# A change to a kernel

A Trainium2 kernel in raw Bass. Each change is traced through the code before it is run; then its result is given, and at the end why.

## The inputs

From the reference program:

~~~python
D_MODEL = 1024
BATCH = 1
SEQ = 256
DEPTH = 2
PLE_DIM = 256
N_EVEN = (DEPTH + 1) // 2
N_ODD = DEPTH // 2
SSD_HEADS = 16
SSD_HEAD_DIM = 64
SSD_INNER = SSD_HEADS * SSD_HEAD_DIM
SSD_GROUPS = 2
SSD_HPG = SSD_HEADS // SSD_GROUPS
SSD_STATE = 128
SSD_CONV = 4
SSD_CHUNK = 128
SSD_XBC = SSD_INNER + 2 * SSD_GROUPS * SSD_STATE
SC_DIM = 1024
SC_CONV = 3
MIX_IN = SSD_INNER + SSD_XBC + SSD_HEADS + 3 * SC_DIM
MIX_OUT = SSD_INNER + SC_DIM
ATTN_HEADS = 16
ATTN_KV_HEADS = 4
ATTN_GROUP = ATTN_HEADS // ATTN_KV_HEADS
ATTN_HEAD_DIM = 64
WINDOW = 128
ATTN_BLOCK = 128
QKV_DIM = (ATTN_HEADS + 2 * ATTN_KV_HEADS) * ATTN_HEAD_DIM
D_FF = ((8 * D_MODEL + 3 * 256 - 1) // (3 * 256)) * 256
ALPHA = (2 * DEPTH) ** 0.25
BETA = (8 * DEPTH) ** -0.25
LN_EPS = 1e-5
RMS_EPS = 1e-5
DEPTH_2 = 1
CHUNK = 64
D_MIX = D_MODEL
HEAD_DIM = 64
D_RWKV = D_MIX // 2
D_SB = D_MIX - D_RWKV
H_RWKV = D_RWKV // HEAD_DIM
H_SB = D_SB // HEAD_DIM
DECAY_LORA = 64
ICLR_LORA = 64
VRES_LORA = 32
def setup_inputs(seed=0):
    out = dict(first_inputs(seed))
    for name, value in second_inputs(seed + 1).items():
        if name != "x":
            out[name + "_2"] = value
    for name, value in third_inputs(seed + 2).items():
        if name != "x":
            out[name + "_3"] = value
    return out
def setup_inputs(seed=0):
    import zlib
    import numpy as np
    out = dict(_drawn_inputs(seed))
    spreads = {}
    factors = {'ssd_conv_b': 6.449,
     'ssd_d': 3.119,
     'ssd_norm_w': 8.0,
     'b_qkv': 5.614,
     'attn_sinks': 8.0,
     'b_o': 3.273,
     'b_ple_gate': 6.59,
     'norm1_g_2': 5.566,
     'norm2_g_2': 18.833,
     'decay_up_2': 4.528,
     'iclr_a0_2': 7.187,
     'k_k_2': 53.048,
     'k_a_2': 3.154,
     'lnx_w_2': 64.0,
     'lnx_b_2': 64.0,
     'q_norm_g_2': 33.081,
     'k_norm_g_2': 45.304,
     'sb_out_g_2': 54.048,
     'router_b_2': 53.896,
     'exp_b1_2': 41.088,
     'exp_b2_2': 64.0,
     'b_ada_3': 4.96,
     'g_pre_3': 3.423,
     'g_post_3': 37.76,
     'g_q_lat_3': 24.439,
     'g_kv_lat_3': 16.622,
     'b_merge_3': 64.0}
    for name, (base, spread) in spreads.items():
        noise = np.random.default_rng([zlib.crc32(name.encode()), seed]).standard_normal(out[name].shape)
        drawn = base * np.exp(spread * noise) if base else spread * noise
        out[name] = jnp.asarray(drawn.astype(out[name].dtype))
    for name, factor in factors.items():
        out[name] = (out[name] * factor).astype(out[name].dtype)
    return out
~~~

## The kernel

This version passes the check below. Parts that the changes do not touch are left out, as marked.

~~~python
import numpy as np
from contextlib import ExitStack
import concourse.bass as bass
from concourse import mybir
F32 = mybir.dt.float32
I32 = mybir.dt.int32
BF16 = mybir.dt.bfloat16
U32 = mybir.dt.uint32
ALU = mybir.AluOpType
ACT = mybir.ActivationFunctionType
AX = mybir.AxisListType.X
P = 128
TOK = 256
NB = TOK // P
D = 1024
DT = D // P
DEPTH = 2
PANEL = 256
# ... lines 19 to 29 left out
HD = 64
# ... lines 31 to 36 left out
RMS_EPS = 1e-6
# ... lines 38 to 55 left out
    at, out = 0, {}
# ... lines 57 to 75 left out
        half = width // 2
# ... lines 77 to 93 left out
    return np.concatenate([np.asarray(m[n], np.float32).reshape(P, w) for n, w in MATRICES], axis=1)
# ... lines 95 to 109 left out
class Signal:
    def __init__(self, sem):
        self.sem, self.base, self.raised = sem, 0, 0
    def at(self, n):
        return self.base + n
# ... lines 115 to 119 left out
    def close(self, n):
        self.base += n
class Core:
    def __init__(self, nc, a, ctx):
# ... lines 124 to 130 left out
        self.ps = ctx.enter_context(nc.psum_tensor("ps", [P, 8, 512], F32))
        self.panel_loaded = [self.counter(f"panel_loaded{s}") for s in range(RING)]
        self.panel_used = self.counter("panel_used")
        self.first_done = self.counter("first_tile_done")
        self.act_evac = self.counter("act_evac")
        self.dve_evac = self.counter("dve_evac")
        self.const_loaded = self.counter("const_loaded")
        self.chain = {e: self.counter(f"{e}_chain") for e in ("pe", "act", "dve", "pool")}
        self.sem_a, self.sem_b, self.sem_c, self.sem_d, self.sem_e = (
            self.counter(n) for n in ("stage_in", "stage_mid", "stage_exp", "stage_mul", "stage_out"))
        self.sem_f, self.sem_g, self.sem_h = self.counter("stage_aux"), self.counter("stage_aux2"), self.counter("stage_end")
        self.shared = [self.counter(f"layer_signal{i}") for i in range(64)]
        self.junk = self.sb("junk", [P, 1])
        self.rstd, self.gain = self.sb("norm_rstd", [P, TOK]), self.sb("norm_gain", [P, DT])
# ... lines 145 to 150 left out
    def sb(self, name, shape, dt=F32):
        return self.ctx.enter_context(self.nc.sbuf_tensor(name, shape, dt))
# ... lines 153 to 155 left out
        at, n = self.v_at[name]
        return self.vec[0:parts, at + i:at + i + 1]
    def vs(self, name):
        at, n = self.v_at[name]
        return self.vec[:, at:at + n]
    def m(self, name, i=0, w=None):
        at, n = self.m_at[name]
        w = w or min(n, P)
        return self.mat[:, at + i * w:at + i * w + w]
    def load_table(self, act, func):
        act.activation(self.junk[:, :], self.v("junk"), func)
    def block(self):
        return self.nc.Block(no_gpsimd_drain=True)
    def link(self, which, eng):
        sig = self.chain[which]
        def link(ins):
            sig.base += 1
            ins.then_inc(sig.sem, 1)
            eng.wait_ge(sig.sem, sig.base)
        return link
def next_panel(core, pe):
    i = core.turn
    slot = core.slot_of(i)
# ... lines 179 to 181 left out
def issue_panels(core, sp, upto):
    while core.issued < min(upto, len(core.stream)):
        i = core.issued
        name, j, k0, kn = core.stream[i]
        slot = core.slot_of(i)
# ... lines 187 to 191 left out
class NormTail:
    def __init__(self, core, out, src, gain, shift):
        self.core, self.out, self.src, self.gain, self.shift_of = core, out, src, gain, shift
        self.scaled, self.ready = core.sem_g, core.sem_h
    def sums(self, pe):
# ... lines 197 to 199 left out
    def root(self, dve):
        pass
    def scale(self, dve):
# ... lines 203 to 205 left out
    def shift(self, act):
# ... lines 207 to 209 left out
    def wait(self, pe, k):
        pe.wait_ge(self.ready.sem, self.ready.at(k + 1))
    def close(self):
        self.scaled.close(DT)
        self.ready.close(DT)
# ... lines 215 to 223 left out
class Woven:
    def __init__(self, programs):
        self.waiting = [[program, 0] for program in programs]
        self.slot = 0
# ... lines 228 to 233 left out
        while any(entry[1] is not None for entry in self.waiting):
            self.advance()
class Weave:
    def __init__(self, pe=(), act=(), dve=(), pool=()):
# ... lines 238 to 244 stand in the diff
    sources, hooks = {p[0]: p[1] for p in parts}, {p[0]: p[2] for p in parts if len(p) > 2}
    mine = []
    i = core.used
    while i < len(core.stream) and (core.stream[i][0] in sources or core.stream[i][0].startswith("ada")):
# ... lines 249 to 252 left out
    kt = {n: max([core.stream[i][2] + core.stream[i][3] for i in own if core.stream[i][0] == n]) for n in sources}
# ... lines 254 to 267 left out
    bank_of, reused, user = {}, {}, {}
# ... lines 269 to 274 left out
        which, n = order[i]
        eng.wait_ge(evac[which].sem, evac[which].at(n))
    core.wait_tile = wait_tile
    def wait_product(eng, i):
        n = unit_of[last_panel[i // 2]]
        if i % 2 == 0:
            eng.wait_ge(core.first_done.sem, core.first_done.at(n + 1))
        else:
            eng.wait_ge(core.panel_used.sem, core.panel_used.at(last_panel[i // 2] + 1))
    core.wait_product = wait_product
    core.bank_of_tile = lambda i: bank_of[unit_of[last_panel[i // 2]], i % 2]
    def wait_bank(pe, n, c):
        if reused[n, c] is not None:
            n, c = reused[n, c]
            q, i = units[n]
            if fast[q]:
                pe.wait_ge(seven.combined.sem, seven.combined.at(fast_panels.index(i) + 1))
            else:
                wait_tile(pe, 2 * q + c)
    with core.block() as block:
# ... lines 295 to 300 left out
        def _(pe):
# ... lines 302 to 304 left out
            for i in own:
                panel, j, k0, kn = core.stream[i]
                turn, w = next_panel(core, pe)
                assert turn == i, (turn, i)
                last = k0 + kn == kt[panel]
# ... lines 310 to 312 left out
                if fast[q]:
                    half, f = kn // 2, fast_panels.index(i)
                    for product in seven.ORDER:
# ... lines 316 to 319 left out
                        seven.wait(pe, product, f, panel, j, k0)
# ... lines 321 to 343 left out
                for c in range(0 if fast[q] or both else 2):
# ... lines 345 to 347 left out
                    if raw is not None and t < raw.COUNT:
                        for m, k in enumerate(raw.ORDER):
                            raw.before(pe, t, m)
                            mm = pe.matmul(core.ps[:, bank_of[n, c], 0:raw.WIDTH], w[:, k * PANEL + c * P:k * PANEL + c * P + P], raw.moving(k),
                                           start=(m == 0), stop=(m == DT - 1))
                    for k in range(kn if raw is None or t >= raw.COUNT else 0):
                        if raw is not None and t == raw.COUNT:
                            raw.wait(pe, k)
                        if source is not None and i == mine[0] and c == 0:
# ... lines 357 to 364 stand in the diff
                        mm.then_inc(core.first_done.sem, 1)
                    if last:
                        woven.advance()
            woven.rest()
            assert core.turn > mine[-1]
        def evacuations(eng, which):
# ... lines 371 to 374 left out
            for i, (e, take, after) in enumerate(tiles):
                q, c = i // 2, i % 2
                n = unit_of[last_panel[q]]
                if fast[q] and c == 0:
                    for panel in [panel for panel in own if pair_of[panel] == q]:
# ... lines 380 to 390 left out
                        eng.wait_ge(core.panel_used.sem, core.panel_used.at(panel + 1))
# ... lines 392 to 394 left out
                if e == which:
                    if fast[q]:
                        f = fast_panels.index(last_panel[q])
                        eng.wait_ge(seven.combined.sem, seven.combined.at(f + 1))
                        part = seven.tile(f, c)
                    else:
                        wait_product(eng, i)
                        part = core.ps[:, bank_of[n, c], 0:TOK]
                    take(eng, part).then_inc(evac[which].sem, 1)
# ... lines 404 to 438 left out
    core.used = mine[-1] + 1
# ... lines 440 to 446 left out
class SevenProducts:
# ... lines 448 to 453 left out
    def __init__(self, core, s, parts, signals):
        def sb(name, shape):
            return s.enter_context(core.nc.sbuf_tensor("seven_" + name, shape, F32))
        self.core, self.names, self.groups = core, tuple(parts), {}
        self.first_pair, self.moving_of, self.keepers = {}, {}, {}
        self.only = {}
# ... lines 460 to 466 left out
        self.stage, self.part = sb("stage", [P, 2, 2 * TOK]), sb("part", [P, 3 * P])
        self.second = sb("second", [P, P])
        self.summed, self.turned, self.copied, self.combined = signals
# ... lines 470 to 473 left out
    def wait(self, pe, product, f, name, j, k0):
        if product in self.SUMMED:
            pe.wait_ge(self.summed.sem, self.summed.at(4 * f + self.SUMMED[product]))
        if product in self.TURNED and j == self.first_pair[name]:
            pe.wait_ge(self.turned.sem, self.turned.at(4 * self.groups[name, k0] + self.TURNED[product]))
# ... lines 479 to 482 left out
        at = tile[0] * PANEL + tile[1] * P
# ... lines 484 to 489 left out
    def sums(self, pool, f, i, fast_panels):
        core, summed = self.core, self.summed
        slot, kn = core.slot_of(i), core.stream[i][3]
# ... lines 493 to 520 left out
    def combine_first(self, dve, link, n, one):
        part = self.part
# ... lines 523 to 529 left out
    def keep(self, dve, link, n, panel):
        name, j, k0, _ = panel
        dve.wait_ge(self.combined.sem, self.combined.at(n + 1))
        link(self.keepers[name](dve, j, k0, self.stage[:, n % 2, :].rearrange("p (t n) -> p t n", n=TOK)))
    def close(self, panels):
        self.summed.close(4 * panels)
        self.turned.close(4 * len(self.groups))
        self.copied.close(panels)
        self.combined.close(panels)
# ... lines 539 to 542 left out
        slot = 0
# ... lines 544 to 547 left out
def bcast(ap, shape):
    return ap.to_broadcast(shape)
def copy_tiles(core, dst, eng="act", func=None, bias=None, scale=1.0):
    def take(m):
        if eng == "dve":
            return lambda e, ps: e.tensor_copy(dst(m), ps)
        if bias is None:
            return lambda e, ps: e.activation(dst(m), ps, func or ACT.Copy, scale=scale)
        return lambda e, ps: e.activation(dst(m), ps, func or ACT.Identity, bias=bias(m), scale=scale)
    return take
class Loaded:
    def __init__(self, sig):
        self.sig = sig
    def wait(self, pe, k):
        if k == 0:
            pe.wait_ge(self.sig.sem, self.sig.at(16))
    def sums(self, pe):
# ... lines 565 to 567 left out
    def shift(self, act):
        pass
    def root(self, dve):
        pass
    def scale(self, dve):
        pass
    def close(self):
        pass
class RmsNorm(NormTail):
    def __init__(self, core, out, g, scale, shift):
        gs = core.gain
        super().__init__(core, out, core.x, lambda k: gs[:, k:k + 1], lambda k: shift[:, k:k + 1])
        self.g, self.one_less = g, scale
        self.squared, self.var, self.rooted, self.summed, self.inverse = core.sem_a, core.sem_b, core.sem_c, core.sem_d, core.sem_e
    def sums(self, pe):
        core = self.core
# ... lines 584 to 588 left out
        core = self.core
# ... lines 590 to 595 left out
        core = self.core
# ... lines 597 to 602 left out
    def close(self):
        super().close()
        self.squared.close(DT)
        for sig in (self.var, self.rooted, self.summed, self.inverse):
            sig.close(1)
def ssd_layer(core, run, s):
    nc, ps = core.nc, core.ps
    ident = core.m("ident")
    def sb(name, shape):
        return s.enter_context(nc.sbuf_tensor(name, shape, F32))
# ... lines 613 to 618 left out
    parts, part_of = (s.enter_context(nc.sbuf_tensor(name, [3 * 32, w], BF16)) for name, w in (("acs_parts", TOK), ("acs_select", 32)))
# ... lines 620 to 622 left out
    xd, sq, rstd = xbc, z, seg
# ... lines 624 to 630 left out
    def conv(link, dve, dst, src, w, n, bias=None):
# ... lines 632 to 639 left out
    tiles = []
    for t in range(XBC_T):
        def take(e, p_, t=t):
            if t >= 2:
                e.wait_ge(conv_done.sem, conv_done.at(t - 1))
            return e.activation(xbp[:, t % 2, 4:4 + TOK], p_, ACT.Copy)
# ... lines 646 to 651 left out
        def take(e, p_, t=t):
            e.wait_ge(core.act_evac.sem, core.act_evac.at(C0 + t + 1))
            return e.tensor_tensor(scp[:, t, 4:4 + TOK], scp[:, t, 4:4 + TOK], p_, ALU.mult)
        def after(e, link, wait_tile, t=t):
# ... lines 656 to 659 left out
        def take(e, p_, t=t):
            return e.tensor_tensor(y_sc[:, t, :], y_sc[:, t, :], p_, ALU.mult)
# ... lines 662 to 684 left out
        link = core.link("act", act)
# ... lines 686 to 706 left out
        link(dve.scalar_tensor_tensor(out=dt[:, :], in0=dt[:, :], scalar=0.0, in1=ab[:, :], op0=ALU.max, op1=ALU.add))
        link(dve.tensor_scalar(ab[:, :], dt[:, :], acc[:, 0:1], -1.0, ALU.mult, ALU.mult))
        for c in range(NB):
            link(dve.tensor_tensor_scan(acs[:, c * P:c * P + P], core.m("ones")[0:16, :],
                                        ab[:, c * P:c * P + P], 0.0, ALU.mult, ALU.add))
# ... lines 712 to 743 left out
        for n, src in enumerate([dt[:, 0:P], dt[:, P:2 * P], acs[:, 0:P], acs[:, P:2 * P], dte[:, :]]):
# ... lines 745 to 789 left out
        for part in range(3):
# ... lines 791 to 825 left out
        link = core.link("dve", dve)
# ... lines 827 to 918 left out
    def close():
        for sig, n in ((acs_split, 1), (x_loaded, 16), (dtw_loaded, 16), (vec_loaded, 16), (mat_loaded, 16), (core.sem_e, 1)):
            sig.close(n)
        for sig, n in zip(core.shared, (1, 1, 1, XBC_T, 3, 1, 1, NB, NB, 1, 1, 1, 1, 1, *(SSD_HEADS,) * 5, DT, DT, DT, 1, 1, 1, DT, 1, 1)):
            sig.close(n)
# ... lines 924 to 927 left out
    def __init__(self, core, run, n, g, b, first, alpha, split, fill, kept=()):
        self.core, self.run, self.n, self.first, self.alpha, self.fill = core, run, n, first, alpha, fill
# ... lines 930 to 932 left out
        self.sem = dict(zip(names, (*core.shared[28:40], *core.shared[61:63])))
# ... lines 934 to 937 left out
    def wait(self, eng, name, i):
        sig = self.sem[name]
        before = self.added_before if name == "x_added_up" else self.n * self.each[name]
        eng.wait_ge(sig.sem, sig.at(before + i))
    def inc(self, name):
        return self.sem[name].sem, 1
# ... lines 944 to 946 left out
        def take(e, p):
            x = self.core.x[:, m, :]
            if m < 6 and self.alpha != 1.0 and not self.split and m // 2 not in self.kept:
                return e.scalar_tensor_tensor(out=x, in0=x, scalar=self.alpha, in1=p, op0=ALU.mult, op1=ALU.add)
            return e.tensor_tensor(x, x, p, ALU.add)
# ... lines 952 to 958 left out
        core, ps, x, sq, ones = self.core, self.core.ps, self.core.x, self.run.sq, self.core.m("ones")
# ... lines 960 to 992 left out
        core, x, sq = self.core, self.core.x, self.run.sq
# ... lines 994 to 1008 left out
        core, x, run = self.core, self.core.x, self.run
# ... lines 1010 to 1016 left out
        core, ps, x, run, rstd = self.core, self.core.ps, self.core.x, self.run, self.core.rstd
        link = core.link("dve", dve)
        def across(t, n):
            return bcast(t[:, :].unsqueeze(1), [P, n, TOK])
        summed = 4 if self.split else 5
# ... lines 1022 to 1036 left out
        link(dve.scalar_tensor_tensor(out=late, in0=late, scalar=self.alpha, in1=across(run.shift, 2), op0=ALU.mult, op1=ALU.add))
# ... lines 1038 to 1048 left out
        link(dve.scalar_tensor_tensor(out=run.shift[:, :], in0=run.offset[:, :], scalar=-1.0, in1=run.offset[:, :], op0=ALU.mult,
                                      op1=ALU.mult))
# ... lines 1051 to 1055 left out
            dve.tensor_tensor(part, part, across(run.offset, 4), ALU.add).then_inc(*self.inc("moved"))
# ... lines 1057 to 1067 left out
    def __init__(self, core, run, first):
        self.core, self.run, self.first = core, run, first
        self.squared, self.var, self.rooted, self.summed, self.inverse = core.sem_a, core.sem_b, core.sem_c, core.sem_d, core.sem_e
    def tensor(self, pe):
        core = self.core
# ... lines 1073 to 1087 left out
        core = self.core
# ... lines 1089 to 1095 left out
    def close(self):
        self.squared.close(DT)
        for sig in (self.var, self.rooted, self.summed, self.inverse):
            sig.close(1)
ADA_BANK = 3
class Modulations:
    def __init__(self, core, run):
        self.core, self.run = core, run
        self.rows_ready, self.folded = core.shared[40:42]
        self.last = {name: max(i for i, p in enumerate(core.stream) if p[0] == name) for name in ("ada2", "ada3")}
    def step(self, pe):
        core = self.core
        i, w = next_panel(core, pe)
        name, j = core.stream[i][0:2]
        which = 0 if name == "ada2" else 1
# ... lines 1111 to 1122 left out
        core, ps, rows = self.core, self.core.ps, self.run.rows
        half = out.shape[-1] // 2
# ... lines 1125 to 1143 left out
    def __init__(self, core, signals, prob, pt, st, mask):
        self.core, self.prob, self.pt, self.st, self.mask = core, prob, pt, st, mask
        names = ("scored", "largest", "shifted", "exped", "summed_up", "inverted", "normed", "turned", "copied", "weighed", "stored")
        self.sem = dict(zip(names, signals))
    def wait(self, eng, name, n):
        eng.wait_ge(self.sem[name].sem, self.sem[name].at(n))
    def inc(self, name):
        return self.sem[name].sem, 1
    def close(self, pairs):
        for name, sig in self.sem.items():
            sig.close(2 * pairs if name in ("scored", "largest") else pairs)
# ... lines 1155 to 1219 left out
    def store(self, dve, p):
        self.wait(dve, "weighed", p + 1)
        out = self.core.ps[:, self.TURN_AT:self.TURN_AT + 2, self.W:self.W + P]
        self.keep(dve, p, out).then_inc(*self.inc("stored"))
# ... lines 1224 to 1240 left out
    def __init__(self, core, run):
        super().__init__(core, core.shared[42:53], run.prob, run.att_pt, run.st, "band")
        self.run = run
        self.v_turned, self.v_copied = core.shared[53:55]
# ... lines 1245 to 1327 left out
    def __init__(self, core, s, bias):
        self.core, self.bias = core, bias
        self.rest = s.enter_context(core.nc.sbuf_tensor("bias_rest", [BIAS_PARTS * N_EXPERTS, N_BIAS], F32))
        self.loaded, self.cast, self.left = core.shared[58:61]
# ... lines 1332 to 1355 left out
    def close(self):
        for sig, n in ((self.loaded, 16 * BIAS_PARTS), (self.cast, 2), (self.left, 2)):
            sig.close(n)
# ... lines 1359 to 1364 left out
        def sb(name, shape):
            return s.enter_context(core.nc.sbuf_tensor(name, shape, F32))
# ... lines 1367 to 1413 left out
        def take(e, ps, m=m):
            core.wait_tile(e, first + m)
            return e.tensor_tensor(gate[:, m, :], gate[:, m, :], ps, ALU.mult)
# ... lines 1417 to 1441 left out
            def take(e, p):
                e.wait_ge(run.residual_ready.sem, run.residual_ready.at(m + 1))
                return add(e, p)
# ... lines 1445 to 1620 left out
    def wait(eng, name, n):
        eng.wait_ge(sem[name].sem, sem[name].at(n))
    def inc(name):
        return sem[name].up()
# ... lines 1625 to 2128 left out
    def wait(eng, name, n):
        eng.wait_ge(sem[name].sem, sem[name].at(n))
    def inc(name):
        return sem[name].sem, 1
    def diagonal(t):
        return t.rearrange("p (i n) -> p i n", n=P)[:, 0:3:2]
# ... lines 2135 to 2319 left out
    def __init__(self, core, y):
        self.core, self.y = core, y
        self.views = []
# ... lines 2323 to 2354 left out
        def sb(name, shape):
            return s.enter_context(core.nc.sbuf_tensor("unscaled_" + name, shape, F32))
# ... lines 2357 to 2360 left out
    def at(self, eng, name, n):
        eng.wait_ge(self.sem[name].sem, self.sem[name].at(n))
    def inc(self, name):
        return self.sem[name].sem, 1
# ... lines 2365 to 2376 left out
    def wait(self, pe, k):
        self.at(pe, "h_ready", k + 1)
    def gpsimd(self, pool):
        pool.tensor_copy(self.xg[:, :, TOK], self.core.mod3[:, 0:8]).then_inc(*self.inc("columns"))
# ... lines 2381 to 2413 left out
    def take(self, t):
        def take(act, ps):
            self.at(act, "scaled", t + 1)
            return act.activation(self.first_tiles[t], self.first_tiles[t], ACT.Identity, bias=self.added[:, t:t + 1])
        return ("act", take, None)
# ... lines 2419 to 2424 left out
    def __init__(self, sig, eng, u, per_turn):
        self.sig, self.eng, self.u, self.per_turn, self.n = sig, eng, u, per_turn, 0
# ... lines 2427 to 2432 left out
def mixture_of_experts(core, h, halves_of_y, modulation, bias, ring, rw):
# ... lines 2434 to 2440 left out
    with ExitStack() as s:
        def sb(name, shape, dt=F32):
            return s.enter_context(nc.sbuf_tensor("moe_" + name, shape, dt))
# ... lines 2444 to 2573 left out
        def sb2(name, shape, dt=F32):
            return s.enter_context(nc.sbuf_tensor("route_" + name, shape, dt))
# ... lines 2576 to 2611 left out
        with core.block() as block:
# ... lines 2613 to 2732 left out
            def _(dve):
# ... lines 2734 to 2857 left out
                last = last_pair(dve)
# ... lines 2859 to 2869 left out
            def _(sp):
# ... lines 2871 to 2903 left out
                last = last_pair(sp)
# ... lines 2905 to 2910 left out
class ExpertRing:
    def __init__(self, core, s):
# ... lines 2913 to 2926 left out
    def panel(self, j, odd=0):
# ... lines 2928 to 2963 left out
class Block3:
    def __init__(self, core, s):
        def sb(name, shape, dt=F32):
            return s.enter_context(core.nc.sbuf_tensor("third_" + name, shape, dt))
# ... lines 2968 to 2974 left out
        self.mb = sb("moba_qkv", [P, 12, TOK])
        self.q, self.kv = sb("mla_q", [P, DT, TOK]), sb("mla_kv", [P, DT + 4, TOK])
        self.merge = sb("merge", [P, 2 * DT, TOK])
        self.half_bias, self.gg = sb("half_bias", [P, 2 * DT]), sb("gg", [P, DT])
        self.part = sb("part", [P, 2, TOK])
        self.vt = sb("vt", [P, 2, NB, 4 * P])
        self.prob, self.pt = sb("prob", [P, 2, 2, 3 * P]), sb("pt", [P, 2, 3 * P])
# ... lines 2982 to 2988 stand in the diff
    ps, ident = core.ps, core.m("ident")
    lat, z, mb, q, kv, merge, part, vt = b3.lat, b3.z, b3.mb, b3.q, b3.kv, b3.merge, b3.part, b3.vt
    names = ("squared", "lat_summed", "lat_var", "lat_root", "lat_inverse", "lat_scaled", "angles_done", "sines_done", "swapped", "taken",
             "roped", "keyed", "v_turned", "v_copied", "biases_ready")
    sem = dict(zip(names, core.shared))
    b3.sem = sem
    def wait(eng, name, n):
        eng.wait_ge(sem[name].sem, sem[name].at(n))
    def inc(name):
        return sem[name].sem, 1
    tiles = [lat[:, 3, :]] + [q[:, t, :] for t in range(DT)] + [mb[:, 4 * (i % 2) + i // 2, :] for i in range(MB_ROPES)]
    source = [4] + [b3.Q0 + t + (t // 4) * 2 + 1 for t in range(DT)] + [
# ... lines 3001 to 3008 left out
    def rotations(pe):
        for i, t in enumerate(tiles):
            yield rope_slot[i]
            if i == MLA_ROPES:
                wait(pe, "v_copied", 2)
            if i == MLA_ROPES + 4:
                wait(pe, "v_copied", 4)
            if i >= 2:
                wait(pe, "taken", i if i >= MLA_ROPES else i - 1)
            pe.wait_ge(core.act_evac.sem, core.act_evac.at(source[i]))
            pe.matmul(ps[:, bank(i), 0:TOK], core.m(turned(i)), t, start=True, stop=True).then_inc(*inc("swapped"))
    def tensor(pe):
        yield 4
        wait(pe, "squared", 1)
# ... lines 3023 to 3029 left out
    def values(pe):
        for n in range(4):
            kind, b = divmod(n, NB)
# ... lines 3033 to 3041 left out
            src = kv[:, DT:, :] if kind == 0 else mb[:, 8:12, :]
# ... lines 3043 to 3061 left out
    def vector(dve):
# ... lines 3063 to 3073 left out
        rs = b3.lat_rs
# ... lines 3075 to 3079 left out
        dve.reciprocal(rs[:, :], rs[:, :]).then_inc(*inc("lat_inverse"))
# ... lines 3081 to 3085 left out
        for i, t in enumerate(tiles):
# ... lines 3087 to 3091 left out
            dve.tensor_tensor(part[:, i % 2, :], ps[:, bank(i), 0:TOK], sin, ALU.mult).then_inc(*inc("taken"))
            link(dve.tensor_tensor(t, t, cos, ALU.mult))
            wait(dve, "taken", i + 1)
            dve.tensor_tensor(t, t, part[:, i % 2, :], ALU.add).then_inc(*inc("roped"))
    def gpsimd(pool):
        wait(pool, "roped", 1)
        for t in range(DT):
            pool.wait_ge(core.act_evac.sem, core.act_evac.at(b3.K0[t] + 1))
            pool.tensor_copy(kv[64:96, t, :], lat[64:96, 3, :]).then_inc(*inc("keyed"))
        yield
    def close():
        for name, n in zip(names, (1, 1, 1, 1, 1, 3, 1, 1, MLA_ROPES + MB_ROPES, MLA_ROPES + MB_ROPES, MLA_ROPES + MB_ROPES, DT, 4, 4, 1)):
            sem[name].close(n)
# ... lines 3105 to 3116 left out
            link(dve.tensor_scalar(out, b3.ang, PI, -PI, ALU.min, ALU.max))
def paired_attention(core, b3):
    ps, ident = core.ps, core.m("ident")
    PAIRS, MLA, W = 8, 4, 3 * P
    prob, pt, st = b3.prob, b3.pt, b3.st
# ... lines 3122 to 3128 stand in the diff
    def wait(eng, name, n):
        eng.wait_ge(sem[name].sem, sem[name].at(n))
    def inc(name):
        return sem[name].sem, 1
    def operands(p, e):
        if p < MLA:
            return b3.q[:, 2 * p + e, :], b3.kv[:, 2 * p + e, :]
# ... lines 3136 to 3140 left out
    def tensor(pe):
        def scores(p):
            if p == 0:
                b3.wait(pe, "lat_var", 1)
            if p >= 1:
                wait(pe, "shifted", p)
            if p < MLA:
                b3.wait(pe, "roped", 1 + 2 * p + 2)
                b3.wait(pe, "keyed", 2 * p + 2)
            else:
                b3.wait(pe, "roped", MLA_ROPES + 2 * (p - MLA) + 2)
# ... lines 3152 to 3156 left out
        def turn(p):
            wait(pe, "normed", p + 1)
            wait(pe, "normed_late", p + 1)
            if p == 0:
                b3.wait(pe, "taken", MLA_ROPES)
            if p >= 1:
                wait(pe, "stored", p)
# ... lines 3164 to 3167 left out
        def weigh(p):
            wait(pe, "copied", p + 1)
            b3.wait(pe, "v_copied", 2 * (p // MLA) + 2)
# ... lines 3171 to 3181 left out
    def vector(dve):
        def shift(p):
# ... lines 3184 to 3197 left out
            dve.tensor_scalar(t[:, 1, :], t[:, 0, :], -1.0, None, ALU.mult).then_inc(*inc("shifted"))
        def normalise(p):
            pr, t = prob[:, p % 2], st[:, p % 2]
            wait(dve, "exped", p + 1)
            dve.reciprocal(t[:, 3, :], t[:, 2, :]).then_inc(*inc("inverted"))
# ... lines 3203 to 3207 left out
        def store(p):
            wait(dve, "summed", p + 1)
            o, z = (t[:, p, :].rearrange("p (b n) -> p b n", n=P) for t in (b3.o, b3.z))
            dve.tensor_tensor(o, ps[:, TURN_AT:TURN_AT + 2, W:W + P], z, ALU.mult).then_inc(*inc("stored"))
# ... lines 3212 to 3216 left out
    def scalar(act):
        def exponentials(p):
            pr, t = prob[:, p % 2], st[:, p % 2]
            wait(act, "shifted", p + 1)
            for b, (lo, hi) in enumerate(spans):
                for e in range(2):
                    x = act.activation(pr[:, e, lo:hi], pr[:, e, lo:hi], ACT.Exp, bias=t[:, 1, 2 * b + e:2 * b + e + 1],
                                       accum_out=t[:, 2, 2 * b + e:2 * b + e + 1])
            x.then_inc(*inc("exped"))
        def normalise(p):
# ... lines 3227 to 3229 left out
            for e in range(2):
                x = act.activation(pr[:, e, lo:hi], pr[:, e, lo:hi], ACT.Copy, scale=t[:, 3, e:e + 1])
            x.then_inc(*inc("normed"))
        def copy(p):
            wait(act, "turned", p + 1)
            if p >= 1:
                wait(act, "summed", p)
# ... lines 3237 to 3288 stand in the diff
        def silu(ms):
            return [("act", copy_tiles(core, lambda m: z[:, m, :], func=ACT.Silu)(m), None) for m in ms]
        def merge_gate(m):
            return ("act", lambda e, p: e.activation(merge[:, m, :], p, ACT.Tanh, bias=b3.half_bias[:, m:m + 1], scale=0.5), None)
        def mla_out(m):
            return ("dve", lambda e, p: e.scalar_tensor_tensor(out=y[:, m, :], in0=merge[:, m, :], scalar=1.0, in1=p, op0=ALU.add,
                                                               op1=ALU.mult), None)
        def moba_out(m):
            gated = merge[:, DT + m, :]
            def take(e, p):
                return e.scalar_tensor_tensor(out=gated, in0=gated, scalar=1.0, in1=p, op0=ALU.add, op1=ALU.mult)
            def after(e, link, wait_tile):
# ... lines 3301 to 3347 stand in the diff
        with ExitStack() as s:
            bias = s.enter_context(nc.sbuf_tensor("bias_parts", [BIAS_PARTS * N_EXPERTS, N_BIAS], BF16))
            first_block(core, bias)
            second_block(core, bias)
        third_block(core)
def tokens_last(x):
    return np.ascontiguousarray(x.reshape(x.shape[0], -1, P).transpose(2, 1, 0))
# ... lines 3355 to 3373 left out
def layout(i):
# ... lines 3375 to 3426 left out
    q_lat, kv_lat, k_rope, z_mla, q_mb, k_mb, v_mb, z_mb, merge = np.split(
# ... lines 3428 to 3438 left out
    a["positions"] = np.ascontiguousarray(np.broadcast_to(f["positions_3"].astype(np.int32).reshape(1, TOK), (P, TOK)))
    return a
def kernel(**inputs):
    import concourse.bacc as bacc
    from concourse.bass_utils import run_bass_kernel_spmd
    nc = bacc.Bacc("TRN2", target_bir_lowering=False, num_devices=1, dynamic_dma_scratch_size=1024)
# ... lines 3445 to 3452 stand in the diff
~~~

## The check

Each version is built for the chip and then run in the instruction-level simulator with its race detector on. The run must end, and the outputs must be finite and agree with the reference within bounds. A version can fail by a data race, a semaphore race, a deadlock, NaN or inf, wrong values, a read of memory that it has not written, or a refusal by the build. The simulator fills memory that was never written with NaN and refuses most reads of bytes that still belong to an earlier tile. The race detector takes semaphore waits and drains, with what follows from them, as order. Queue order serves between TensorE's matmuls and transposes, except in the row-tile case below; on another engine it does not order a compute instruction's write after an earlier compute instruction's read, whatever the distance. It also counts as data races, when nothing orders them, two engines on one PSUM bank and 32-partition quadrant, reads included; two matmuls from different row tiles of one tiling mode into one bank and quadrant; and two Pool instructions in which different Q7 cores both read or both write the same 16 partitions, the cores being counted from each operand's start partition. A wait on an engine's compute instruction covers its earlier compute instructions. Most reads of SBUF or PSUM bytes last written under another tensor's name are refused, padding included.

## Change 1, to the kernel above

~~~diff
--- before.py
+++ after.py
@@ -238,7 +238,7 @@
         self.programs = {"pe": pe, "act": act, "dve": dve, "pool": pool}
     def on(self, which, eng):
         return Woven([program(eng) for program in self.programs[which]])
-def linear(core, name, src, tiles, head=None, act_work=None, pool_work=None, source=None, sync_work=None, weave=None, banks=4, seven=None, raw=None, by_rows=()):
+def linear(core, name, src, tiles, head=None, act_work=None, pool_work=None, source=None, sync_work=None, weave=None, banks=4, seven=None, raw=None, by_rows=(), by_tokens=()):
     nc = core.nc
     weave = weave or Weave()
     parts = [(name, src)] if src is not None else name
@@ -357,8 +357,11 @@
                             source.wait(pe, k)
                         if hook is not None and c == 0:
                             hook(pe, k0 + k)
-                        mm = pe.matmul(core.ps[:, bank_of[n, c], 0:TOK], w[:, k * PANEL + c * P:k * PANEL + c * P + P],
-                                       sources[panel](k0 + k), start=(k0 + k == 0), stop=(k0 + k == kt[panel] - 1))
+                        if panel in by_tokens:
+                            held, moved = sources[panel](k0 + k)[:, c * P:c * P + P], w[:, k * PANEL:k * PANEL + PANEL]
+                        else:
+                            held, moved = w[:, k * PANEL + c * P:k * PANEL + c * P + P], sources[panel](k0 + k)
+                        mm = pe.matmul(core.ps[:, bank_of[n, c], 0:TOK], held, moved, start=(k0 + k == 0), stop=(k0 + k == kt[panel] - 1))
                     if c == 1:
                         mm.then_inc(core.panel_used.sem, 1)
                     elif last:
@@ -2982,7 +2985,10 @@
         self.st = sb("st", [P, 2, 4, 4])
         self.o = sb("o", [P, 8, TOK])
         self.lat_sq = self.merge[:, 0:3, :]
-        self.y, self.out, self.out_sq = self.h, self.mb[:, 0:DT, :], self.q
+        self.y = self.h
+        self.x_rows, self.out_rows = sb("x_rows", [P, NB, D]), sb("out_rows", [P, NB, D])
+        self.gg_row = sb("gg_row", [P, D])
+        self.row_sums, self.row_var = sb("row_sums", [P, NB, 4]), sb("row_var", [P, NB, 2])
 ROPE_BANK, SCORE_AT, TURN_AT = 3, 4, 6
 MLA_ROPES, MB_ROPES = 9, 8
 def projections(core, b3):
@@ -3122,7 +3128,7 @@
     names = ("scored", "shifted", "exped", "inverted", "normed", "normed_late", "turned", "copied", "summed", "stored")
     sem = dict(zip(names, core.shared[15:]))
     largest = core.chain["pool"]
-    SCORE = (28, 35, 42, 45, 48, 51, 54, 57)
+    SCORE = (27, 33, 42, 45, 48, 51, 54, 57)
     TURN = (34, 41, 44, 47, 50, 53, 56, 59)
     WEIGH = (40, 42, 45, 48, 51, 54, 57, 62)
     spans = ((0, P), (P, W))
@@ -3237,52 +3243,135 @@
             act.activation(pt[:, :, :], ps[:, TURN_AT:TURN_AT + 2, 0:W], ACT.Copy).then_inc(*inc("copied"))
         steps = sorted([(SCORE[p], 1, p, exponentials) for p in range(PAIRS)] + [(SCORE[p] + 1, 0, p, normalise) for p in range(PAIRS)] + [
             (TURN[p], 2, p, copy) for p in range(PAIRS)], key=lambda x: x[:2])
+        yield SCORE[0] - 3
+        core.load_table(act, ACT.Exp)
         for slot, _, p, step in steps:
             yield slot
             step(p)
     def close():
         for name in names:
             sem[name].close(2 * PAIRS if name == "scored" else PAIRS)
-    b3.stored = sem["stored"]
+    b3.stored, b3.shifted = sem["stored"], sem["shifted"]
     return tensor, scalar, vector, close
-def last_norm(core, b3, first):
-    ps, x = core.ps, core.x
-    out, sq, rs = b3.out, b3.out_sq, core.rstd
-    squared, var, root, summed, inverse, added = core.sem_a, core.sem_b, core.sem_c, core.sem_d, core.sem_e, core.sem_f
-    def tensor(pe):
-        for m in range(DT):
-            yield min(first + m + 1, first + DT - 1)
-            pe.wait_ge(squared.sem, squared.at(m + 1))
-            mm = pe.matmul(ps[:, 4, 0:TOK], core.m("ones"), sq[:, m, :], start=(m == 0), stop=(m == DT - 1))
-        mm.then_inc(summed.sem, 1)
-    def scalar(act):
-        yield first - 1
+class LastNorm:
+    X_SLOTS, GG_SLOT, X_BANKS = (61, 63, 65, 67), 70, (3, 4, 5, 3)
+    def __init__(self, core, b3, first):
+        self.core, self.b3, self.first = core, b3, first
+        names = ("squared", "var", "root", "gg_on_diagonal", "gg_spread", "added", "x_turned", "x_copied")
+        self.sem = dict(zip(names, (core.sem_a, core.sem_b, core.sem_c, core.sem_d, core.sem_e, core.sem_f, core.sem_g, core.sem_h)))
+        self.sem["gg_copied"] = core.shared[39]
+    def wait(self, eng, name, n):
+        eng.wait_ge(self.sem[name].sem, self.sem[name].at(n))
+    def inc(self, name):
+        return self.sem[name].sem, 1
+    def diagonal(self):
+        return self.b3.out_rows[:, 0, :].rearrange("p (k n) -> p k n", n=P)
+    def tensor(self, pe):
+        core, b3 = self.core, self.b3
+        for g, slot in enumerate(self.X_SLOTS):
+            yield slot
+            if g == 0:
+                b3.wait(pe, "taken", MLA_ROPES + MB_ROPES)
+                b3.wait(pe, "v_copied", 4)
+                pe.wait_ge(b3.shifted.sem, b3.shifted.at(8))
+            if g == 3:
+                self.wait(pe, "x_copied", 1)
+            for i in range(4):
+                c, k = divmod(4 * g + i, DT)
+                mm = pe.transpose(core.ps[:, self.X_BANKS[g], i * P:i * P + P], core.x[:, k, c * P:c * P + P], core.m("ident"))
+            mm.then_inc(*self.inc("x_turned"))
+        yield self.GG_SLOT
+        self.wait(pe, "gg_on_diagonal", 1)
+        self.wait(pe, "x_copied", 3)
+        for k in range(DT):
+            mm = pe.matmul(core.ps[:, 4 + k // 4, k % 4 * P:k % 4 * P + P], core.m("ones"), self.diagonal()[:, k, :], start=True, stop=True)
+        mm.then_inc(*self.inc("gg_spread"))
+    def gpsimd(self, pool):
+        yield 30
+        b3 = self.b3
+        b3.wait(pool, "biases_ready", 1)
+        b3.wait(pool, "keyed", DT)
+        pool.tensor_tensor(self.diagonal(), bcast(self.core.m("ident").unsqueeze(1), [P, DT, P]),
+                           bcast(b3.gg[:, :].unsqueeze(2), [P, DT, P]), ALU.mult).then_inc(*self.inc("gg_on_diagonal"))
+    def scalar(self, act):
+        core, b3 = self.core, self.b3
+        flat = b3.x_rows[:, :, :].rearrange("p c n -> p (c n)")
+        for g, slot in enumerate(self.X_SLOTS):
+            yield slot
+            self.wait(act, "x_turned", g + 1)
+            act.activation(flat[:, 512 * g:512 * g + 512], core.ps[:, self.X_BANKS[g], :], ACT.Copy).then_inc(*self.inc("x_copied"))
+        yield self.GG_SLOT
+        self.wait(act, "gg_spread", 1)
+        for i in range(2):
+            act.activation(b3.gg_row[:, 512 * i:512 * i + 512], core.ps[:, 4 + i, :], ACT.Copy).then_inc(*self.inc("gg_copied"))
         core.load_table(act, ACT.Sqrt)
-        yield first + DT - 1
-        act.wait_ge(var.sem, var.at(1))
-        act.activation(rs[:, :], rs[:, :], ACT.Sqrt).then_inc(root.sem, 1)
-        for half in range(2):
-            act.wait_ge(added.sem, added.at(half + 1))
-            act.dma_start(core.a["out"][:, 4 * half:4 * half + 4, :], x[:, 4 * half:4 * half + 4, :]).then_inc(core.const_loaded.sem, 16)
-        act.wait_ge(core.const_loaded.sem, core.const_loaded.at(48))
-    def vector(dve):
-        yield first + DT - 1
-        dve.wait_ge(summed.sem, summed.at(1))
-        dve.tensor_scalar(rs[:, :], ps[:, 4, 0:TOK], 1.0 / D, RMS_EPS, ALU.mult, ALU.add).then_inc(var.sem, 1)
-        dve.wait_ge(root.sem, root.at(1))
-        dve.reciprocal(rs[:, :], rs[:, :]).then_inc(inverse.sem, 1)
-        dve.wait_ge(inverse.sem, inverse.at(1))
-        link = core.link("dve", dve)
-        for half in range(2):
-            part = slice(4 * half, 4 * half + 4)
-            link(dve.tensor_tensor(out[:, part, :], out[:, part, :], bcast(rs[:, :].unsqueeze(1), [P, 4, TOK]), ALU.mult))
-            dve.tensor_tensor(x[:, part, :], x[:, part, :], out[:, part, :], ALU.add).then_inc(added.sem, 1)
-    return tensor, scalar, vector
+        for t in range(DT):
+            yield self.first + t
+            q, c = divmod(t, NB)
+            core.wait_product(act, self.first + t)
+            act.activation(b3.q[:, t, :], core.ps[:, core.bank_of_tile(self.first + t), 0:PANEL], ACT.Square, scale=0.5,
+                           accum_out=b3.row_sums[:, c, q:q + 1]).then_inc(*self.inc("squared"))
+            if q == 3:
+                self.wait(act, "var", c + 1)
+                act.activation(b3.row_var[:, c, 1:2], b3.row_var[:, c, 1:2], ACT.Sqrt).then_inc(*self.inc("root"))
+    def take(self, t):
+        b3 = self.b3
+        q, c = divmod(t, NB)
+        part = slice(q * PANEL, q * PANEL + PANEL)
+        def take(dve, ps):
+            if t == 0:
+                self.wait(dve, "gg_copied", 2)
+            self.wait(dve, "squared", t + 1)
+            if q == 3:
+                self.variance(dve, c)
+            return dve.tensor_tensor(b3.out_rows[:, c, part], ps, b3.gg_row[:, part], ALU.mult)
+        return ("dve", take, None)
+    def variance(self, dve, c):
+        sums, var = self.b3.row_sums, self.b3.row_var
+        dve.scalar_tensor_tensor(out=var[:, c, 1:2], in0=sums[:, c, 3:4], scalar=1.0 / D, in1=var[:, c, 0:1], op0=ALU.mult,
+                                 op1=ALU.add).then_inc(*self.inc("var"))
+    def vector(self, dve):
+        b3 = self.b3
+        link = self.core.link("dve", dve)
+        sums, var, x, out = b3.row_sums, b3.row_var, b3.x_rows, b3.out_rows
+        def before_last(c):
+            self.wait(dve, "squared", 5 + c)
+            link(dve.tensor_reduce(var[:, c, 0:1], sums[:, c, 0:3], AX, ALU.add))
+            link(dve.tensor_scalar(var[:, c, 0:1], var[:, c, 0:1], 1.0 / D, RMS_EPS, ALU.mult, ALU.add))
+        def inverse(c):
+            self.wait(dve, "root", c + 1)
+            link(dve.reciprocal(var[:, c, 1:2], var[:, c, 1:2]))
+        def add(c, half):
+            part = slice(512 * half, 512 * half + 512)
+            dve.scalar_tensor_tensor(out=x[:, c, part], in0=out[:, c, part], scalar=var[:, c, 1:2], in1=x[:, c, part], op0=ALU.mult,
+                                     op1=ALU.add).then_inc(*self.inc("added"))
+        for c in range(NB):
+            yield self.first + 4 + c
+            before_last(c)
+        yield self.first + 6
+        self.wait(dve, "x_copied", 4)
+        for c in range(NB):
+            if c == 1:
+                yield self.first + 7
+            inverse(c)
+            add(c, 0)
+            add(c, 1)
+    def store(self, sp):
+        core, x = self.core, self.b3.x_rows
+        for n in range(2 * NB):
+            c, half = divmod(n, 2)
+            self.wait(sp, "added", n + 1)
+            sp.dma_start(core.a["out"][:, c, 512 * half:512 * half + 512], x[:, c, 512 * half:512 * half + 512]).then_inc(core.const_loaded.sem, 16)
+        sp.wait_ge(core.const_loaded.sem, core.const_loaded.at(80))
+    def close(self):
+        for name, n in (("squared", DT), ("var", 2), ("root", 2), ("gg_on_diagonal", 1), ("gg_spread", 1), ("added", 4), ("x_turned", 4),
+                        ("x_copied", 4), ("gg_copied", 2)):
+            self.sem[name].close(n)
 def third_block(core):
     nc, x = core.nc, core.x
     with ExitStack() as s:
         b3 = Block3(core, s)
-        lat, z, mb, q, kv, merge, o, y, out, h = b3.lat, b3.z, b3.mb, b3.q, b3.kv, b3.merge, b3.o, b3.y, b3.out, b3.h
+        lat, z, mb, q, kv, merge, o, y, h = b3.lat, b3.z, b3.mb, b3.q, b3.kv, b3.merge, b3.o, b3.y, b3.h
         start = UnscaledStart(core, s, h, [lat[:, m, :] for m in range(4)])
         def plain(dst, ms):
             return [("act", copy_tiles(core, lambda m: dst[:, m, :])(m), None) for m in ms]
@@ -3301,47 +3390,42 @@
                 wait_tile(e, OB0 + m)
                 e.tensor_tensor(y[:, m, :], y[:, m, :], gated, ALU.add).then_inc(y_ready.sem, 1)
             return ("dve", take, after)
-        def scaled_out(m):
-            def take(e, p):
-                e.activation(b3.out_sq[:, m, :], p, ACT.Square, scale=0.5).then_inc(core.sem_a.sem, 1)
-                return e.activation(out[:, m, :], p, ACT.Copy, scale=b3.gg[:, m:m + 1])
-            return ("act", take, None)
         tiles = ([start.take(t) for t in range(start.COUNT)] + plain(mb, range(4)) + silu(range(4)) + plain(q, range(4)) + silu((4, 5)) + plain(q, range(4, 8))
                  + silu((6, 7)) + plain(kv, range(4)) + plain(mb, (4, 5)) + plain(kv, range(8, 12)) + plain(mb, (6, 7))
                  + plain(kv, range(4, 8)) + plain(mb, range(8, 12)) + [merge_gate(m) for m in range(16)])
         OM0 = len(tiles)
         OB0, OUT0 = OM0 + DT, OM0 + 2 * DT
-        tiles += [mla_out(m) for m in range(DT)] + [moba_out(m) for m in range(DT)] + [scaled_out(m) for m in range(DT)]
+        last = LastNorm(core, b3, OUT0)
+        tiles += [mla_out(m) for m in range(DT)] + [moba_out(m) for m in range(DT)] + [last.take(t) for t in range(DT)]
         b3.Q0, b3.MQ0, b3.MK0, b3.V0, b3.MV0, b3.K0 = 12, 4, 28, 30, 40, (24, 25, 26, 27, 36, 37, 38, 39)
         pe_work, act_work, dve_work, pool_work, close = projections(core, b3)
         def wait(eng, name, n):
             eng.wait_ge(b3.sem[name].sem, b3.sem[name].at(n))
         b3.wait = wait
         pe_att, act_att, dve_att, close_att = paired_attention(core, b3)
-        pe_last, act_last, dve_last = last_norm(core, b3, OUT0)
         y_ready = core.shared[25]
         def outputs(pe):
             yield OM0 - 1
             pe.wait_ge(b3.stored.sem, b3.stored.at(4))
             yield OB0 - 1
             pe.wait_ge(b3.stored.sem, b3.stored.at(8))
-            yield OUT0 - 1
-            pe.wait_ge(y_ready.sem, y_ready.at(DT))
         def positions(act):
             act.dma_start(b3.pos_int[:, :], core.a["positions"]).then_inc(core.const_loaded.sem, 16)
         def merge_biases(act):
             yield 43
             wait(act, "biases_ready", 1)
+        def joined(pe, k):
+            pe.wait_ge(y_ready.sem, y_ready.at(k + 1))
         sources = [("w_in3", lambda k: h[:, k, :]), ("w_uq", lambda k: lat[:, k, :]), ("w_ukv", lambda k: lat[:, 2, :]),
-                   ("w_om", lambda k: o[:, k, :]), ("w_ob", lambda k: o[:, 4 + k, :]), ("w_out3", lambda k: y[:, k, :])]
-        linear(core, sources, None, tiles, act_work=positions, banks=3, raw=start,
-               weave=Weave((*pe_work, pe_att, outputs, pe_last), (start.shift, act_work, act_att, merge_biases, act_last),
-                           (dve_work, dve_att, dve_last), (pool_work,)))
+                   ("w_om", lambda k: o[:, k, :]), ("w_ob", lambda k: o[:, 4 + k, :]), ("w_out3", lambda k: y[:, k, :], joined)]
+        linear(core, sources, None, tiles, act_work=positions, sync_work=last.store, banks=3, raw=start, by_tokens=("w_out3",),
+               weave=Weave((*pe_work, pe_att, outputs, last.tensor), (start.shift, act_work, act_att, merge_biases, last.scalar),
+                           (dve_work, dve_att, last.vector), (pool_work, last.gpsimd)))
+        last.close()
         close()
         close_att()
-        for sig, n in ((core.sem_a, DT), (core.sem_b, 1), (core.sem_c, 1), (core.sem_d, 1), (core.sem_e, 1), (core.sem_f, 2), (y_ready, DT)):
-            sig.close(n)
-        core.const_loaded.close(48)
+        y_ready.close(DT)
+        core.const_loaded.close(80)
 def blocks_kernel(nc, a):
     with ExitStack() as ctx:
         core = Core(nc, a, ctx)
@@ -3445,8 +3529,8 @@
     arrays = layout(inputs)
     a = {n: nc.dram_tensor(f"{n}_dram", v.shape, mybir.dt.from_np(v.dtype), kind="ExternalInput").ap()
          for n, v in arrays.items()}
-    a["out"] = nc.dram_tensor("out_dram", (P, DT, TOK), F32, kind="ExternalOutput").ap()
+    a["out"] = nc.dram_tensor("out_dram", (P, NB, D), F32, kind="ExternalOutput").ap()
     blocks_kernel(nc, a)
     r = run_bass_kernel_spmd(nc, [{f"{n}_dram": v for n, v in arrays.items()}], core_ids=[0])
     out = r.results[0]["out_dram"]
-    return np.ascontiguousarray(out.transpose(2, 1, 0)).reshape(1, TOK, D)
+    return np.ascontiguousarray(out.transpose(1, 0, 2)).reshape(1, TOK, D)
~~~

### Trace

1. Hunks in order.
- `linear` gains `by_tokens`.
- Matmul: for a `by_tokens` panel the activations become stationary and the panel `w[:, k*PANEL:k*PANEL+PANEL]` moves. The output `ps[:, bank, 0:TOK]` stays 256 wide.
- `Block3`: `out` and `out_sq` go. New tensors are `x_rows`, `out_rows` [P,2,1024], `gg_row` [P,1024], `row_sums`, `row_var`.
- `SCORE[0:2]` goes from 28, 35 to 27, 33.
- Attention `scalar` gains `load_table(Exp)` at slot 24. `b3.shifted` is exported.
- `last_norm` is replaced by `LastNorm`: PSUM banks 3, 4, 5, 3 for the transposes and 4, 5 for gg. Semaphores are `sem_a`..`sem_h` and `shared[39]`.
- `scaled_out` goes.
- `third_block`: `last.take` tiles on DVE, hook `joined`, `sync_work=last.store`, `const_loaded.close(80)`.
- Output dram becomes (P, NB, D), transposed (1,0,2).

2. Tile numbers. `start.COUNT` = 4 (`MQ0` = 4). Then 4+4+4+2+4+2 ends at 24 (`K0` starts at 24), and 4+2+4+2+4+4 ends at 44. Sixteen merge tiles give OM0 = 60, OB0 = 68, OUT0 = 76. `first` = 76, and tiles 76..83 have `q, c = divmod(t, 2)`.

3. Matmul by tokens. `held` = `y[:, k, c*128:c*128+128]`, 128×128. `moved` is 128×256. Tile 2q+c holds tokens of block c against output columns q*256..q*256+255, which matches `part = slice(q*PANEL, ...)` and `out_rows[:, c, part]`. `joined` waits `y_ready.at(k+1)` at c = 0 for each k, and c = 1 follows on TensorE. That replaces the removed `y_ready.at(DT)` wait.

4. Scores moved earlier. `scores(1)` at slot 33 waits `shifted` 1, `roped` 5 and `keyed` 4. TURN[0] = 34 now follows it. Does `shift(0)` depend on anything TensorE issues after slot 33? It reads the scores of slot 27, so not as printed. The DVE attention slots and `rope_slot` are left out, so `keyed` at slot 27 cannot be traced.

5. Transposes of x. For g = 0, i = 0..3 gives c = 0, k = 0..3 into bank 3. g = 1 gives k = 4..7 into bank 4. g = 2 gives c = 1, k = 0..3 into bank 5. g = 3 gives k = 4..7 into bank 3. The flat offsets 0, 512, 1024, 1536 match `x_rows[:, c, :]`.
- Bank 3 (rope) is freed by `taken` 17 and `v_copied` 4.
- Banks 4 and 5 (`SCORE_AT`) are freed by `shifted.at(8)`.
- The reuse of bank 3 at g = 3 waits `x_copied` 1.
- The gg matmuls into banks 4 and 5 wait `x_copied` 3, which covers copies 2 and 3.
- The linear rotation uses `banks=3`, and the turns use 6 and 7.

These pairs are ordered.

6. Diagonal. Pool writes `out_rows[:, 0, :]` after `biases_ready` and `keyed` 8. Its operands `ident` and `gg` are in SBUF, legal for GpSimd. TensorE reads it after `gg_on_diagonal`. DVE overwrites it in `take(0)` after `gg_copied` 2. That follows `gg_spread`, which sits on the last gg matmul. Each gg matmul has `start=True, stop=True` on its own columns, so the cleared bits harm no sum. `gg_row[p, k*128+n]` = `gg[n, k]`, the gain of channel k*128+n.

7. ACT and DVE on the product bank. ACT squares tile 76+t after `wait_product`. DVE's take waits `squared` t+1 before reading the same bank. TensorE reuses the bank after `dve_evac`. The two readers never overlap. `b3.q[:, t, :]` is written under its own name. Its last earlier readers, the score matmuls, precede the product that ACT waits on.

8. Variance chain. `before_last(c)` waits `squared` 5+c. For c = 0 that is t = 4 (q = 2, c = 0), so `sums[:, 0, 0:3]` is complete. For c = 1 it is t = 5. Both instructions are linked.
- `variance` in `take(6)` follows the wait for `squared` 7 and raises `var` 1.
- ACT at t = 6 raises `squared` 7, waits `var` 1, and raises `root` 1. At t = 7 the values are 8, 2, 2.
- `inverse(c)` waits `root` c+1 and is linked.

No cycle appears provided slot 82's DVE work comes after `take(6)`. The body of `Woven.advance` is left out. The old `last_norm.vector` gives a constraint: at `first + DT - 1` it needed all squares. The new `before_last(0)` at `first+4` needs `squared` 5, which fits slot n running after tile n.

9. `add` reads `out_rows`, written by DVE itself. The DVE order from slot 82 is: `take(6)` = [`variance(0)`, `tensor_tensor` into `out_rows[:, 0, 768:1024]` with `then_inc(dve_evac)`], wait `x_copied` 4, wait `root` 1, linked `reciprocal`, `add(0,0)`, `add(0,1)`. No `wait_tile` is printed before the adds. Is the read after write ordered? The Trainium skill, "VectorE: DVE Perf Modes", states that the per-op drain does not make a same-engine read after write safe, so a semaphore is needed.
- `root` 1 follows `var` 1, raised by `variance(0)`. That precedes the take's write, so it does not cover it.
- The `reciprocal` comes after the take on DVE, and `link` makes DVE wait on its increment. By the check's rule a wait on an engine's compute instruction covers its earlier compute instructions, so `take(0)`..`take(6)` are complete before `add(0,0)`.
- For c = 1 at slot 83, `take(7)`, then the linked `reciprocal`, then the adds: closed by the same line, `link(dve.reciprocal(...))`.

10. Neighbours on DVE. `add(0,0)` and `add(0,1)` touch disjoint halves of x. `take(7)` writes `out[:, 1, ...]` while the adds read `out[:, 0, ...]`. `variance(1)` writes `var[:, 1, 1:2]` while the adds read `var[:, 0, 1:2]`, a different word. The `reciprocal` rewrites what ACT wrote, after `root`. The x rows come from ACT under `x_copied` 4.

11. Values. `Square` with `scale=0.5` is kept. var = (s0+s1+s2)/D + eps + s3/D, then the root, then the reciprocal. The result is x + p·gg·rstd, as in the removed code. `accum_out` writes each `row_sums` word once. The host maps out[p, c, d] to token c*128+p.

12. Semaphores. The closes equal the increments: squared 8, var 2, root 2, added 4, x_turned 4, x_copied 4, gg_copied 2. `const_loaded` gets 16 from positions plus 4×16 = 80, where it was 16+32 = 48. The wait at 16 for positions is followed, through the angle chain, by everything that raises `added`, so store increments cannot meet it. `shared[39]` lies outside 0..25. `UnscaledStart`'s semaphore names are left out, and so is the place where `sync_work` runs relative to the panel issues.

13. Space. Growth is 8192+8192+4096+32+16 = 20528 bytes per partition. The printed `Block3` tensors come to about 69 KiB. The ring and core sizes are left out, so no total can be formed.

14. Weighing. No printed line shows a fault. The riskiest new access is `add` reading `out_rows` just written by `take` on the same engine, and `link(dve.reciprocal(...))` closes it. The open risks lie in omitted lines: the slot order at 27 and 33, SBUF space, and semaphore sharing with `UnscaledStart`. The forecast is a pass.

Verdict before the run: it passes the check (chance of passing: 69 in 100).

### Result

The version passed the check.

## Why change 1 passed

A near version failed with a data race:

~~~text
RaceCondition: Single-core race (core 0)
WRITE(third_row_sq) without proper synchronization with prior op WRITE(third_row_sq) which is Activation instruction #772, but this WRITE is only synchronized with Activation instructions through #767.
Prior Instruction I-13714 : ACT Activation wait:S[first_tile_done]>=174 out=[dt.float32@third_row_sq_set:[[256, 128], [1, 256]], dt.float32@third_row_sums_set:[[8, 128], [1, 1]]] in=[dt.float32@ps_set+512:[[4096, 128], [1, 256]], 0, 0.5, 0] func=ActivationFunctionType.Square  update:S[stage_in]++1
[cut]
~~~

From that version to this one (the hunks that bear on the fault; 3 others are left out):

~~~diff
--- before.py
+++ after.py
@@ -2988,5 +2988,5 @@
         self.y = self.h
         self.x_rows, self.out_rows = sb("x_rows", [P, NB, D]), sb("out_rows", [P, NB, D])
-        self.gg_row, self.row_sq = sb("gg_row", [P, D]), sb("row_sq", [P, PANEL])
+        self.gg_row = sb("gg_row", [P, D])
         self.row_sums, self.row_var = sb("row_sums", [P, NB, 4]), sb("row_var", [P, NB, 2])
 ROPE_BANK, SCORE_AT, TURN_AT = 3, 4, 6
@@ -3310,5 +3310,5 @@
             q, c = divmod(t, NB)
             core.wait_product(act, self.first + t)
-            act.activation(b3.row_sq[:, :], core.ps[:, core.bank_of_tile(self.first + t), 0:PANEL], ACT.Square, scale=0.5,
+            act.activation(b3.q[:, t, :], core.ps[:, core.bank_of_tile(self.first + t), 0:PANEL], ACT.Square, scale=0.5,
                            accum_out=b3.row_sums[:, c, q:q + 1]).then_inc(*self.inc("squared"))
             if q == 3:
~~~

The place most easily broken is the `Square` in `LastNorm.scalar`. Eight ScalarE `Square` activations run in one loop, with a `Sqrt` after the seventh and after the eighth, each `Square` kept only for its `accum_out`, yet each also writes a 256-wide main output.

The near version sent all eight to `b3.row_sq[:, :]`. The message names a write after a write on `third_row_sq`. The prior one is I-13714, the `Square` that waits on `first_tile_done`. Its `third_row_sums_set` operand shows no offset, so it is likely t = 0. The later write is cut from the message and is likely t = 1, whose only printed wait is `core.wait_product`, a TensorE semaphore that does not follow `squared`.

The rule comes from the check and the message: outside TensorE, order comes from waits and drains, and this write was synchronized only through #767 while the prior was #772.

This version writes `b3.q[:, t, :]`, eight disjoint slices, so no two squares share bytes. The removed `scaled_out` was protected the same way, by `out_sq[:, m, :]` on `self.q`. The last readers of `q`, the score matmuls, precede the product that ScalarE waits on.

The Trainium skill, "PSUM — Partial Sum Buffer", calls the ScalarE queue strict FIFO. The chip is not run.

The trace in hindsight. The forecast was right. Steps 7 and 9 hold in what they checked: the wait on `squared` before each take, and `link(dve.reciprocal(...))` before the adds. Step 7 checked the name and readers of `b3.q[:, t, :]` but never tested square against square, the pair that failed in the near version.

Step 13 is false: "about 69 KiB"; the printed older tensors sum to 12+8+12+16+2+8+6+3+8 = 75 KiB, plus 224 bytes.

Steps 4, 8, 12 and 13 rested on left-out lines: the `shift` body, `Woven.advance`, the positions wait, the ring size. The pass settles, for the build and simulator, slots 27 and 33, SBUF space, `shared[39]` and the placing of `sync_work`.

To carry over. When a loop of ScalarE activations is added only for `accum_out`, check the discarded main output too: each trip needs its own slice, or a wait that follows the previous trip's increment, or an explicit drain between the trips.
